# A change to a kernel

A Trainium2 kernel in raw Bass. Each change is traced through the code before it is run; then its result is given, and at the end why.

## The inputs

From the reference program:

~~~python
D_MODEL = 1024
BATCH = 1
SEQ = 1024
DEPTH = 1
CHUNK = 64
Q_BLOCK = 128
MLA_HEADS = 8
QK_NOPE_DIM = 64
QK_ROPE_DIM = 32
QK_HEAD_DIM = QK_NOPE_DIM + QK_ROPE_DIM
V_HEAD_DIM = 64
MLA_WIDTH = MLA_HEADS * V_HEAD_DIM
Q_LORA_RANK = 256
KV_LORA_RANK = 128
ROPE_THETA = 10000.0
RNN_WIDTH = 512
RNN_BLOCKS = 8
RNN_BLOCK_DIM = RNN_WIDTH // RNN_BLOCKS
CONV_WIDTH = 4
LRU_C = 8.0
MIX_WIDTH = MLA_WIDTH + RNN_WIDTH
IN_SPLITS = (Q_LORA_RANK, KV_LORA_RANK, QK_ROPE_DIM, MLA_WIDTH, RNN_WIDTH, RNN_WIDTH)
IN_WIDTH = sum(IN_SPLITS)
NORM_EPS = 1e-6
kernel_name = "hymba_mla_rglru_chunk_causal"
_drawn_inputs = setup_inputs
def setup_inputs(seed: int = 0) -> dict:
    key = jax.random.key(seed)
    ks = jax.random.split(key, 20)
    f32 = jnp.float32
    def w(k, shape, fan_in):
        return jax.random.normal(k, shape, f32) * (fan_in ** -0.5)
    def gain(k, shape):
        return 1.0 + 0.05 * jax.random.normal(k, shape, f32)
    def bias(k, shape):
        return 0.01 * jax.random.normal(k, shape, f32)
    u = jax.random.uniform(ks[13], (DEPTH, RNN_WIDTH), f32, 0.9, 0.999)
    base = u ** (1.0 / LRU_C)
    lru_param = jnp.log(base) - jnp.log1p(-base)
    return {
        "x": jax.random.normal(ks[0], (BATCH, SEQ, D_MODEL), f32),
        "norm_in_g": gain(ks[1], (DEPTH, D_MODEL)),
        "w_in": w(ks[2], (DEPTH, D_MODEL, IN_WIDTH), D_MODEL),
        "q_norm_g": gain(ks[3], (DEPTH, Q_LORA_RANK)),
        "w_q_b": w(ks[4], (DEPTH, Q_LORA_RANK, MLA_HEADS * QK_HEAD_DIM), Q_LORA_RANK),
        "kv_norm_g": gain(ks[5], (DEPTH, KV_LORA_RANK)),
        "w_kv_b": w(ks[6], (DEPTH, KV_LORA_RANK, MLA_HEADS * (QK_NOPE_DIM + V_HEAD_DIM)), KV_LORA_RANK),
        "conv_w": w(ks[7], (DEPTH, CONV_WIDTH, RNN_WIDTH), CONV_WIDTH),
        "conv_b": bias(ks[8], (DEPTH, RNN_WIDTH)),
        "w_rg_a": w(ks[9], (DEPTH, RNN_BLOCKS, RNN_BLOCK_DIM, RNN_BLOCK_DIM), RNN_BLOCK_DIM),
        "b_rg_a": bias(ks[10], (DEPTH, RNN_WIDTH)),
        "w_rg_x": w(ks[11], (DEPTH, RNN_BLOCKS, RNN_BLOCK_DIM, RNN_BLOCK_DIM), RNN_BLOCK_DIM),
        "b_rg_x": bias(ks[12], (DEPTH, RNN_WIDTH)),
        "lru_param": lru_param,
        "out_norm_mla_g": gain(ks[14], (DEPTH, MLA_WIDTH)),
        "out_norm_rnn_g": gain(ks[15], (DEPTH, RNN_WIDTH)),
        "w_out": w(ks[16], (DEPTH, MIX_WIDTH, D_MODEL), MIX_WIDTH),
        "final_norm_g": gain(ks[17], (D_MODEL,)),
    }
def setup_inputs(seed=0):
    import zlib
    import numpy as np
    out = dict(_drawn_inputs(seed))
    spreads = {}
    factors = {'q_norm_g': 3.41,
     'b_rg_a': 42.146,
     'b_rg_x': 34.144,
     'out_norm_mla_g': 3.356,
     'out_norm_rnn_g': 3.01}
    for name, (base, spread) in spreads.items():
        noise = np.random.default_rng([zlib.crc32(name.encode()), seed]).standard_normal(out[name].shape)
        drawn = base * np.exp(spread * noise) if base else spread * noise
        out[name] = __import__('jax').numpy.asarray(drawn.astype(out[name].dtype))
    for name, factor in factors.items():
        out[name] = (out[name] * factor).astype(out[name].dtype)
    return out
~~~

## The kernel

This version passes the check below. Parts that the changes do not touch are left out, as marked.

~~~python
import concourse.bass as bass
from concourse import mybir
F32 = mybir.dt.float32
F32R = mybir.dt.float32r
BF16 = mybir.dt.bfloat16
ALU = mybir.AluOpType
ACT = mybir.ActivationFunctionType
AX = mybir.AxisListType
P = 128
SEQ, D = 1024, 1024
NT = SEQ // P
KD = D // P
HALF = 512
H, NOPE, ROPE, VD = 8, 64, 32, 64
QK = NOPE + ROPE
QR, KVR = 256, 128
LAT = QR + KVR + ROPE
RNN = 512
NC = RNN // P
EPS = 1e-6
SCALE = float(QK) ** -0.5
MASKED = -2.0 ** 127
COL_GM, COL_X, COL_GR = LAT, LAT + RNN, LAT + 2 * RNN
CHUNKS = [("x", c, COL_X + P * c) for c in range(NC)] + \
         [("gr", c, COL_GR + P * c) for c in range(NC)] + \
         [("gm", c, COL_GM + P * c) for c in range(NC)]
def attention_steps():
    steps = [("V", 0, i) for i in range(4)] + [("K", 0, 0), ("K", 0, 1), ("Q", 0, 0), ("Q", 0, 1)]
    steps += [("S", 0, t) for t in range(4)]
    late = None
    for h in range(H):
        for g in range(2):
            n, keys = 2 * h + g, 4 * g + 4
            between = [[] for _ in range(keys)]
            if g == 0:
                for j in range(4):
                    between[j] += [("S", h, 4 + j)]
                if h % 2 == 0 and h + 2 < H:
                    between[1] += [("K", h // 2 + 1, 0)]
                    between[3] += [("K", h // 2 + 1, 1)]
            elif h + 1 < H:
                between[1] += [("Q", h + 1, 0)]
                between[3] += [("Q", h + 1, 1)]
                for j in range(4):
                    between[4 + j] += [("S", h + 1, j)]
            if late is not None:
                between[0] += [("C", late)]
            if h == 4 and g == 0:
                steps += [("V", 1, 0), ("V", 1, 1)]
                between[0] += [("V", 1, 2)]
                between[2] += [("V", 1, 3)]
            steps += [("T", n, 0)]
            for j in range(keys):
                if j + 1 < keys:
                    steps += [("T", n, j + 1)]
                steps += between[j]
                steps += [("PV", n, j)]
            steps += [("Y", n)]
            late = n
    return steps + [("C", late)]
def build(nc, a, out):
    KB = 1024
    base = (nc.sbuf_base + 31) // 32 * 32
    def at(name, shape, off, dt=F32):
        return nc.alloc_sbuf_tensor_at(name, shape, dt, offset=base + int(off))
    off = [0]
    def small(name, shape, dt=F32):
        n = 4 if dt != BF16 else 2
        for s in shape[1:]:
            n *= s
        t = at(name, shape, off[0], dt)
        off[0] += (n + 31) // 32 * 32
        return t
    trig = small("trig", [P, SEQ])
    ident = small("ident", [P, P])
# ... lines 76 to 101 left out
    nmax = small("nmax", [P, H * NT])
    bias_s = small("bias_s", [P, H * NT])
# ... lines 104 to 113 left out
    R2 = R1 + 50.5 * KB
# ... lines 115 to 122 left out
    hT_h = at("hT_h", [P, KD, SEQ], R2, F32R)
    hT_l = at("hT_l", [P, KD, SEQ], R2 + 32 * KB, F32R)
    cw_h = [at(f"cw_h{i}", [P, KD, P], R2 + (64 + 4 * i) * KB, F32R) for i in range(2)]
    cw_l = [at(f"cw_l{i}", [P, KD, P], R2 + (72 + 4 * i) * KB, F32R) for i in range(2)]
# ... lines 127 to 149 left out
    kh = at("kh", [P, 4, SEQ], R2, F32R)
    kl = at("kl", [P, 4, SEQ], R2 + 16 * KB, F32R)
    qh = at("qh", [P, SEQ], R2 + 32 * KB, F32R)
    ql = at("ql", [P, SEQ], R2 + 36 * KB, F32R)
    qt = [at(f"qt{i}", [P, HALF], R2 + (40 + 2 * i) * KB) for i in range(2)]
    vv = at("vv", [P, NT, 4, P], R2 + 44 * KB, F32R)
    probs = [at("probs0", [P, 4, HALF], R2 + 76 * KB), at("probs1", [P, 4, SEQ], R2 + 60 * KB)]
    slot4 = [B0, B0 + 4 * KB, B0 + 8 * KB, B0 + 12 * KB, R1, R1 + 4 * KB, R1 + 8 * KB, R1 + 12 * KB]
    wr_h = [at(f"wr_h{c}", [P, D], slot4[c], F32R) for c in range(NC)]
    wr_l = [at(f"wr_l{c}", [P, D], slot4[4 + c], F32R) for c in range(NC)]
    slot4 = [B0 + 16 * KB, B0 + 20 * KB, R1 + 16 * KB, R1 + 20 * KB, R2, R2 + 4 * KB, R2 + 16 * KB, R2 + 20 * KB]
    yr_h = [at(f"yr_h{c}", [P, SEQ], slot4[c], F32R) for c in range(NC)]
    yr_l = [at(f"yr_l{c}", [P, SEQ], slot4[4 + c], F32R) for c in range(NC)]
# ... lines 163 to 171 left out
    ps = nc.alloc_psum_tensor("ps", [P, 8, HALF], F32)
    def f32(ap):
        return ap.bitcast(F32)
    from contextlib import ExitStack
    ctx = ExitStack()
    def sem(name):
        return ctx.enter_context(nc.semaphore(name))
# ... lines 179 to 200 left out
    z_ready = sem("z_ready")
# ... lines 202 to 216 left out
    sig_ready = sem("sig_ready")
# ... lines 218 to 238 left out
    s_ready = sem("s_ready")
    max_ready = sem("max_ready")
    p_ready = sem("p_ready")
    pt_ready = sem("pt_ready")
    pthi_ready = sem("pthi_ready")
    ptlo_ready = sem("ptlo_ready")
    pv_done = sem("pv_done")
# ... lines 246 to 270 left out
    USE_LAT, USE_CHUNK = 0, 4
    USE_Q, USE_KV = USE_CHUNK + len(CHUNKS), USE_CHUNK + len(CHUNKS) + 2
    USE_WR, USE_WM = USE_KV + 1, USE_KV + 1 + NC
# ... lines 274 to 276 left out
    def raw_landed(use):
        return raw_in[use % 2], 16 * sum(raw_parts.get(u, 1) for u in range(use % 2, use + 1, 2))
    def split_of(use):
        return raw_split[use % 2], use // 2 + 1
    def passes(hi_a, lo_a, hi_b, lo_b):
        return ((hi_a, hi_b), (hi_a, lo_b), (lo_a, hi_b))
    def z_bank(m):
        return ps[:, 4 + m % 4, :]
    def z_use(c, half):
        return NT + 2 * c + half
    steps = attention_steps()
    MISC = [s for s in steps if s[0] in "VKQC"]
    FIRST_MISC = 8
    misc_no = {s: i for i, s in enumerate(MISC)}
    s_no = {s: i for i, s in enumerate(s for s in steps if s[0] == "S")}
    t_no = {("T",) + s[1:]: i for i, s in enumerate(s for s in steps if s[0] == "T")}
    q_no = {s: i for i, s in enumerate(s for s in steps if s[0] == "Q")}
    def misc_bank(i):
        return 4 + i % 4 if i < FIRST_MISC else 7
    def misc_before(i):
        if i < 4:
            return 0
        return i - 3 if i < FIRST_MISC else i
    def query_tiles(n, j):
        return max(0, j - 4 * (n % 2))
    uses = [("R", 0)] + [u for t in range(NT) for u in ([("R", t + 1)] if t + 1 < NT else []) + [("M", t)]]
    def out_banks(kind, t):
        b = 2 * (uses.index((kind, t)) % 3)
        return ps[:, b:b + 2, :].rearrange("p b n -> p (b n)")
    block = ctx.enter_context(nc.Block())
    @block.sync
    def _(sp_):
        def load(t, src, s):
            sp_.dma_start(t, src).then_inc(s, 16)
        def x_load(t):
            if t >= 3:
                sp_.wait_ge(xT_ready, 2 * (t - 3) + 2)
            load(xst[t % 3][:, :], x_t[t], x_in[t % 3])
        def raw_load(use):
            dst = raw[use % 2]
            if use >= 2:
                sp_.wait_ge(*split_of(use - 2))
            s = raw_in[use % 2]
            if use < USE_CHUNK:
# ... lines 321 to 382 left out
    N_CONST = 2 + 2 + 6 + 1
    @block.tensor
    def _(pe):
        def transpose_h(t):
            pe.wait_ge(h_ready, t + 1)
            for b in range(2):
                if t >= 1:
                    pe.wait_ge(hlo_ready, 2 * (t - 1) + b + 1)
                for k in range(4):
                    mm = pe.transpose(ps[:, b, P * k:P * k + P], xst[t % 3][:, P * (4 * b + k):P * (4 * b + k) + P], ident[:, :])
                mm.then_inc(xT_ready, 1)
        def z_free(m):
            if m < 4:
                return
            u = m - 4
            if u < NT:
                pe.wait_ge(latn_ready, u + 1)
            else:
                kind, c, _ = CHUNKS[(u - NT) // 2]
                if kind == "x":
                    pe.wait_ge(xpad_ready, u - NT + 1)
                else:
                    pe.wait_ge(gate_done, u - NT - 2 * NC + 1)
        def latents(t):
            z_free(t)
            for b in range(2):
                pe.wait_ge(hlo_ready, 2 * t + b + 1)
                for k in range(4 * b, 4 * b + 4):
                    if t == 0 and k % 2 == 0:
                        pe.wait_ge(*split_of(USE_LAT + k // 2))
                    for n, (l, r) in enumerate(passes(hT_h, hT_l, lat_w_h, lat_w_l)):
                        mm = pe.matmul(z_bank(t)[:, 0:LAT], l[:, k, P * t:P * t + P], r[:, k, :],
                                       start=(k == 0 and n == 0), stop=(k == KD - 1 and n == 2))
            mm.then_inc(z_ready, 1)
        def transpose_latents(t):
            pe.wait_ge(latn_ready, t + 1)
            pe.wait_ge(zstat_ready, t + 1)
            if t >= 1:
                pe.wait_ge(latlo_ready, t)
            for k in range(3):
                pe.transpose(ps[:, 2, P * k:P * k + P], latn[t % 2][:, P * k:P * k + P], ident[:, :])
            pe.transpose(ps[:, 2, 3 * P:4 * P], krs[t % 2][:, :], ident[:, :]).then_inc(latT_ready, 1)
        def chunk(c):
            pe.wait_ge(*split_of(USE_CHUNK + c))
            for half in range(2):
                m = z_use(c, half)
                z_free(m)
                for k in range(KD):
                    for n, (l, r) in enumerate(passes(cw_h[c % 2], cw_l[c % 2], hT_h, hT_l)):
                        mm = pe.matmul(z_bank(m), l[:, k, :], r[:, k, HALF * half:HALF * half + HALF],
                                       start=(k == 0 and n == 0), stop=(k == KD - 1 and n == 2))
                mm.then_inc(z_ready, 1)
        def gates(c):
            if c == 0:
                pe.wait_ge(gw_ready, 1)
            pe.wait_ge(xrs_ready, c + 1)
            for g in range(2):
                for half in range(2):
                    u = 4 * c + 2 * g + half
                    if u >= 2:
                        pe.wait_ge(sig_ready, u - 1)
                    elif u == 0:
                        pe.wait_ge(latlo_ready, NT)
                    for n, (l, r) in enumerate(passes(gw_h, gw_l, xr_h, xr_l)):
                        mm = pe.matmul(ps[:, 2 + u % 2, :], l[:, g, c, :], r[:, HALF * half:HALF * half + HALF],
                                       start=(n == 0), stop=(n == 2))
                    mm.then_inc(gate_ready, 1)
        pe.wait_ge(first_in, 32)
        transpose_h(0)
        for t in range(NT):
            if t + 1 < NT:
                transpose_h(t + 1)
            latents(t)
            if t >= 1:
                transpose_latents(t - 1)
        transpose_latents(NT - 1)
        for c in range(len(CHUNKS)):
            chunk(c)
            if 2 <= c < 2 + NC:
                gates(c - 2)
        pe.wait_ge(hsq_summed, NC - 1)
        for t in range(NT):
            mm = pe.matmul(ps[:, 0, t:t + 1], sq_sum[:, P * t:P * t + P], one_col[:, :], start=True, stop=True)
        mm.then_inc(ssr_ready, 1)
        def misc(step):
            i = misc_no[step]
            if misc_before(i):
                pe.wait_ge(misc_done, misc_before(i))
# ... lines 471 to 474 left out
            if i == 0:
                for use in range(USE_Q, USE_KV + 1):
                    pe.wait_ge(*split_of(use))
            if kind == "V":
                _, half, part = step
# ... lines 480 to 496 left out
            else:
                _, n_item = step
                pe.wait_ge(yT_copied, n_item + 1)
                for tt in range(4):
                    mm = pe.matmul(bank[:, VD * tt:VD * tt + VD], yTs[:, P * tt:P * tt + P], stack[:, :],
                                   start=(tt == 0), stop=True, skip_group_check=True)
            mm.then_inc(misc_ready, 1)
        def scores(h, t):
            k = s_no[("S", h, t)]
            pe.wait_ge(q_ready, 2 * h + 1 + t // 4)
            pe.wait_ge(misc_done, misc_no[("K", h // 2, t // 4)] + 1)
            if h == 0:
                pe.wait_ge(krope_ready, 1)
            elif h < 4:
                pe.wait_ge(krope_copied, 2 * h)
            if k >= 2:
                pe.wait_ge(p_ready, k - 1)
            elif k == 0:
                pe.wait_ge(ssr_copied, 1)
            else:
                pe.wait_ge(sig_ready, 4 * NC)
            n_keys = P * (t + 1)
            chunks = [(0, min(HALF, n_keys))] + ([(HALF, n_keys)] if n_keys > HALF else [])
            q0 = P * t
            b0 = 2 * (k % 2)
            kslot = 2 * (h // 2 % 2) + h % 2
            for n, (q, ks) in enumerate(((qh, (kh, kl)), (ql, (kh,)))):
                for m, kk in enumerate(ks):
                    for c, (lo, hi) in enumerate(chunks):
                        mm = pe.matmul(ps[:, b0 + c, 0:hi - lo], q[0:QK, q0:q0 + P], kk[0:QK, kslot, lo:hi],
                                       start=(n == 0 and m == 0), stop=(n == 1), skip_group_check=True)
                if n == 0:
                    c = len(chunks) - 1
                    pe.matmul(ps[:, b0 + c, n_keys - 64 - chunks[c][0]:n_keys - chunks[c][0]], half_rows[:, :],
                              masked[:, :], start=False, stop=False, skip_group_check=True)
            mm.then_inc(s_ready, 1)
        def transpose_probs(n, j):
            h, g = divmod(n, 2)
            u = t_no[("T", n, j)]
            if j == 0:
                pe.wait_ge(p_ready, s_no[("S", h, 4 * g + 3)] + 1)
            if u >= 2:
                pe.wait_ge(ptlo_ready, u - 1)
            elif u == 0:
                pe.wait_ge(misc_done, FIRST_MISC)
            for tt in range(query_tiles(n, j), 4):
                mm = pe.transpose(ps[:, 4 + u % 2, P * tt:P * tt + P], probs[g][:, tt, P * j:P * j + P], ident[:, :])
            mm.then_inc(pt_ready, 1)
        def pv(n, j):
            h, g = divmod(n, 2)
            u = t_no[("T", n, j)]
            pe.wait_ge(ptlo_ready, u + 1)
            if j == 0:
                pe.wait_ge(misc_done, misc_no[("V", h // 4, 1 if g == 0 else 3)] + 1)
                if n >= 1:
                    pe.wait_ge(yT_copied, n)
            c0 = P * query_tiles(n, j)
            for m, pt in enumerate((pth, ptl)):
                mm = pe.matmul(ps[:, 6, c0:HALF], vv[:, j, h % 4, :], pt[u % 2][:, c0:HALF],
                               start=(j == 0 and m == 0), stop=(j == 4 * g + 3 and m == 1), skip_group_check=True)
            mm.then_inc(pv_done, 1)
        for step in steps:
            if step[0] in "VKQC":
# ... lines 560 to 566 left out
        def transpose_y(t):
            pe.wait_ge(misc_done, len(MISC))
            if t >= 2:
                pe.wait_ge(ymf_ready, t - 1)
            for b in range(NC):
                mm = pe.transpose(ps[:, 6 + t % 2, P * b:P * b + P], ynat[:, t, P * b:P * b + P], ident[:, :])
            mm.then_inc(ymT_ready, 1)
        def project(kind, t, ys_h, ys_l, w_h, w_l):
            i = uses.index((kind, t))
            if i >= 3:
                k, tb = uses[i - 3]
                pe.wait_ge(r_added if k == "R" else m_added, tb + 1)
            elif i == 0:
                pe.wait_ge(p_ready, H * NT)
                pe.wait_ge(ptlo_ready, len(t_no))
            b0 = 2 * (i % 3)
            for c in range(NC):
                if kind == "R" and t == 0:
                    pe.wait_ge(*split_of(USE_WR + c))
                    pe.wait_ge(yr_lo, c + 1)
                if kind == "M" and t == 0:
# ... lines 588 to 593 left out
        def project_r(t):
            project("R", t, lambda c: yr_h[c][:, P * t:P * t + P], lambda c: yr_l[c][:, P * t:P * t + P], wr_h, wr_l)
        def project_m(t):
            pe.wait_ge(ymlo_ready, t + 1)
            project("M", t, lambda c: ym_h[t % 2][:, c, :], lambda c: ym_l[t % 2][:, c, :], wm_h, wm_l)
# ... lines 599 to 606 left out
    def _(act):
        def split_latent_weights(k):
            s, v = raw_landed(USE_LAT + k)
            act.wait_ge(s, v)
            act.activation(lat_w_h[:, 2 * k:2 * k + 2, :], raw[k % 2][:, 0:2 * LAT].rearrange("p (k n) -> p k n", k=2),
                           ACT.Copy).then_inc(latw_hi, 1)
        def square_x(t):
            act.wait_ge(x_in[t % 3], 16 * (t // 3 + 1))
            if t >= 3:
                act.wait_ge(ssqx_ready, t - 2)
            act.activation(junk[t % 3], xst[t % 3][:, :], ACT.Square, accum_out=ssq_x[:, t:t + 1]).then_inc(ssqx_ready, 1)
        def h_hi(t):
            for b in range(2):
                act.wait_ge(xT_ready, 2 * t + b + 1)
                act.activation(hT_h[:, 4 * b:4 * b + 4, P * t:P * t + P],
                               ps[:, b, :].rearrange("p (k n) -> p k n", k=4), ACT.Copy).then_inc(hhi_ready, 1)
        def latent_stats(t):
            act.wait_ge(z_ready, t + 1)
            z = z_bank(t)
            unused = yrT[:, :, :].rearrange("p c n -> p (c n)")[:, (QR + KVR) * t:(QR + KVR) * (t + 1)]
            act.activation(unused[:, 0:QR], z[:, 0:QR], ACT.Square, accum_out=ssq_z[:, t, 0:1])
            act.activation(unused[:, QR:], z[:, QR:QR + KVR], ACT.Square, accum_out=ssq_z[:, t, 1:2])
            if t >= 2:
                act.wait_ge(latT_ready, t - 1)
            kr = krs[t % 2]
            act.activation(kr[:, 64:96], z[:, QR + KVR:LAT], ACT.Copy)
            act.activation(kr[:, 96:112], z[:, QR + KVR + 16:LAT], ACT.Copy)
            act.activation(kr[:, 112:128], z[:, QR + KVR:QR + KVR + 16], ACT.Copy).then_inc(zstat_ready, 1)
        def latents_hi(t):
            act.wait_ge(latT_ready, t + 1)
            act.activation(latT_h[:, :, P * t:P * t + P], ps[:, 2, 0:3 * P].rearrange("p (k n) -> p k n", k=3),
                           ACT.Copy).then_inc(lathi_ready, 1)
# ... lines 639 to 645 left out
        act.wait_ge(sp_in, 1)
        act.activation(sp[:, 2, :], sp[:, 1, :], ACT.Exp, scale=-1.0).then_inc(lru_exp, 1)
        for i in range(1, NT + 3):
            if 2 <= i < NT:
# ... lines 650 to 656 left out
        def gate_sigmoid(c, g):
            dst, bias = ((ra, bias_a), (iu, bias_x))[g]
            for half in range(2):
                u = 4 * c + 2 * g + half
                act.wait_ge(gate_ready, u + 1)
                if c >= 1 and half == 0:
                    act.wait_ge(scan_done, c)
                act.activation(dst[:, HALF * half:HALF * half + HALF], ps[:, 2 + u % 2, :], ACT.Sigmoid,
                               bias=bias[:, c:c + 1]).then_inc(sig_ready, 1)
        def decay(c):
            act.wait_ge(sig_ready, 4 * c + 4)
            if c == 0:
                act.wait_ge(sp_ready, 1)
            if c >= 1:
                act.wait_ge(yr_done, c)
            act.activation(mh[:, :], ra[:, :], ACT.Exp, scale=sp16[:, c:c + 1]).then_inc(exp_ready, 1)
            act.activation(ra[:, :], ra[:, :], ACT.Exp, scale=sp8[:, c:c + 1]).then_inc(exp_ready, 1)
            act.wait_ge(min_ready, c + 1)
            act.activation(mh[:, :], mh[:, :], ACT.Sqrt, bias=1.0).then_inc(sqrt_ready, 1)
        def square_h(c):
            act.wait_ge(scan_done, c + 1)
            if c >= 2:
                act.wait_ge(hsq_summed, c - 1)
            act.activation(sq_sum[:, :] if c == 0 else hsq[:, :], mh[:, :], ACT.Square).then_inc(hsq_ready, 1)
        def chunk_out(c):
            kind, cc, _ = CHUNKS[c]
            for half in range(2):
                m = z_use(c, half)
                act.wait_ge(z_ready, m + 1)
                if kind == "x":
                    if cc >= 1 and half == 0:
                        act.wait_ge(conv_done, cc)
                    if cc == 0 and half == 0:
                        act.wait_ge(latlo_ready, NT)
                    act.activation(xpad[:, 3 + HALF * half:3 + HALF * half + HALF], z_bank(m), ACT.Copy).then_inc(xpad_ready, 1)
                else:
                    u = 2 * (c - NC) + half
                    if u >= 2:
                        act.wait_ge(gate_done, u - 1)
                    act.activation(sg[u % 2][:, :], z_bank(m), ACT.Sigmoid).then_inc(sg_ready, 1)
        for c in range(len(CHUNKS)):
            if 3 <= c < 3 + NC:
# ... lines 699 to 703 left out
            if 3 <= c < 3 + NC:
                decay(c - 3)
        act.wait_ge(z_ready, NT + 2 * len(CHUNKS))
        act.activation(kh[64:96, 0, :], kpe[64:96, :], ACT.Copy).then_inc(krope_hi, 1)
        def misc_hi(step):
            i = misc_no[step]
            kind = step[0]
            bank = ps[:, misc_bank(i), :]
            if kind == "C":
                return
            act.wait_ge(misc_ready, i + 1)
            if kind == "V":
                _, half, part = step
                if half == 1 and part == 0:
                    act.wait_ge(pv_done, t_no[("T", 7, 7)] + 1)
                act.activation(vv[:, 2 * part:2 * part + 2, :, 0:VD],
                               bank.rearrange("p (j h d) -> p j h d", j=2, h=4), ACT.Copy).then_inc(mhi_ready, 1)
            elif kind == "K":
                _, pair, half = step
                if pair >= 2:
                    act.wait_ge(s_ready, s_no[("S", 2 * pair - 3, 7)] + 1)
                c = slice(HALF * half, HALF * half + HALF)
                act.activation(kh[0:64, 2 * (pair % 2), c], bank[0:64, :], ACT.Copy)
                act.activation(kh[0:64, 2 * (pair % 2) + 1, c], bank[64:128, :], ACT.Copy).then_inc(mhi_ready, 1)
            else:
                _, h, half = step
                if h >= 1:
                    act.wait_ge(s_ready, s_no[("S", h - 1, 7)] + 1)
                c = slice(HALF * half, HALF * half + HALF)
                act.activation(qh[0:64, c], bank[0:64, :], ACT.Copy).then_inc(mhi_ready, 1)
        def exponentials(h, t):
            k = s_no[("S", h, t)]
            g, tt = divmod(t, 4)
            act.wait_ge(max_ready, k + 1)
            if h >= 1 and tt == 0:
                n = 2 * (h - 1) + g
                act.wait_ge(pt_ready, t_no[("T", n, 4 * g + 3)] + 1)
            b0 = 2 * (k % 2)
            n_keys = P * (t + 1)
            act.activation(probs[g][:, tt, 0:n_keys], ps[:, b0:b0 + 2, :].rearrange("p b n -> p (b n)")[:, 0:n_keys],
                           ACT.Exp, bias=bias_s[:, NT * h + t:NT * h + t + 1], scale=SCALE,
                           accum_out=rsum[:, NT * h + t:NT * h + t + 1]).then_inc(p_ready, 1)
        def probs_hi(n, j):
            u = t_no[("T", n, j)]
            act.wait_ge(pt_ready, u + 1)
            if u >= 2:
                act.wait_ge(pv_done, u - 1)
            c0 = P * query_tiles(n, j)
            act.activation(pth[u % 2][:, c0:HALF], ps[:, 4 + u % 2, c0:HALF], ACT.Copy).then_inc(pthi_ready, 1)
        def copy_y(n):
            act.wait_ge(pv_done, t_no[("T", n, 4 * (n % 2) + 3)] + 1)
            if n >= 1:
                act.wait_ge(misc_ready, misc_no[("C", n - 1)] + 1)
            act.activation(yTs[:, :], ps[:, 6, :], ACT.Copy).then_inc(yT_copied, 1)
        for step in steps:
            if step[0] in "VKQC":
                misc_hi(step)
            elif step[0] == "S":
                exponentials(*step[1:])
            elif step[0] == "T":
                probs_hi(*step[1:])
            elif step[0] == "Y":
                copy_y(*step[1:])
        def split_wm(c):
            s, v = raw_landed(USE_WM + c)
            act.wait_ge(s, v)
            act.activation(wm_h[c][:, :], raw[(USE_WM + c) % 2][:, :], ACT.Copy).then_inc(wm_hi, 1)
        def square_y(t):
            act.wait_ge(misc_done, len(MISC))
            if t >= 2:
                act.wait_ge(ssm_ready, t - 1)
            act.activation(trig[:, HALF * (t % 2):HALF * (t % 2) + HALF], ynat[:, t, :], ACT.Square, accum_out=ssq_m[:, t:t + 1]).then_inc(ssm_ready, 1)
        def y_hi(t):
            act.wait_ge(ymf_ready, t + 1)
            if t >= 2:
                act.wait_ge(m_ready, t - 1)
            act.activation(ym_h[t % 2][:, :, :], ymf[:, :, :], ACT.Copy).then_inc(ymhi_ready, 1)
        act.wait_ge(pt_ready, len(t_no))
        act.wait_ge(pv_done, len(t_no))
        for c in range(NC):
            split_wm(c)
# ... lines 785 to 787 left out
        def square_out(t):
            act.wait_ge(m_added, t + 1)
            if t >= 4:
                act.wait_ge(sso_ready, t - 3)
            act.activation(yrT[:, t % 4, :], xres[t % 4][:, :], ACT.Square, accum_out=ssq_o[:, t:t + 1]).then_inc(sso_ready, 1)
# ... lines 793 to 802 left out
    def _(dve):
        own = [0]
        def after(ins):
            own[0] += 1
            ins.then_inc(dve_own, 1)
            dve.wait_ge(dve_own, own[0])
        def split_latent_weights(k):
            dve.wait_ge(latw_hi, k + 1)
            r = raw[k % 2][:, 0:2 * LAT].rearrange("p (k n) -> p k n", k=2)
            dve.tensor_tensor(lat_w_l[:, 2 * k:2 * k + 2, :], r, f32(lat_w_h[:, 2 * k:2 * k + 2, :]), ALU.subtract)\
               .then_inc(raw_split[k % 2], 1)
        def normalise_x(t):
            dve.wait_ge(rstdx_ready, t + 1)
            x = xst[t % 3]
            dve.scalar_tensor_tensor(x[:, :], x[:, :], rstd_x[:, t:t + 1], g_in_row[:, :], ALU.mult, ALU.mult)\
               .then_inc(h_ready, 1)
        def h_lo(t):
            for b in range(2):
                dve.wait_ge(hhi_ready, 2 * t + b + 1)
                dve.tensor_tensor(hT_l[:, 4 * b:4 * b + 4, P * t:P * t + P], ps[:, b, :].rearrange("p (k n) -> p k n", k=4),
                                  f32(hT_h[:, 4 * b:4 * b + 4, P * t:P * t + P]), ALU.subtract).then_inc(hlo_ready, 1)
        def normalise_latents(t):
            dve.wait_ge(rstdz_ready, t + 1)
            if t >= 2:
                dve.wait_ge(latT_ready, t - 1)
            z = z_bank(t)
            dve.scalar_tensor_tensor(latn[t % 2][:, 0:QR], z[:, 0:QR], rstd_z[:, t, 0:1], g_lat_row[:, 0:QR], ALU.mult, ALU.mult)
            dve.scalar_tensor_tensor(latn[t % 2][:, QR:], z[:, QR:QR + KVR], rstd_z[:, t, 1:2], g_lat_row[:, QR:],
                                     ALU.mult, ALU.mult).then_inc(latn_ready, 1)
        def latents_lo(t):
            c = slice(P * t, P * t + P)
            dve.wait_ge(lathi_ready, t + 1)
            dve.tensor_tensor(latT_l[:, :, c], ps[:, 2, 0:3 * P].rearrange("p (k n) -> p k n", k=3),
                              f32(latT_h[:, :, c]), ALU.subtract)
            kr = ps[:, 2, 3 * P:4 * P]
            dve.tensor_tensor(rope_t[64:96, :], kr[96:128, :], trig[96:128, c], ALU.mult)
            dve.tensor_tensor(kpe[64:96, c], kr[64:96, :], trig[64:96, c], ALU.mult).then_inc(kpe_half, 1)
            dve.wait_ge(kpe_half, t + 1)
            dve.tensor_tensor(kpe[64:96, c], kpe[64:96, c], rope_t[64:96, :], ALU.add).then_inc(latlo_ready, 1)
        def softplus_start():
            after(dve.tensor_scalar(sp[:, 0, :], lru[:, :], -1.0, None, ALU.mult))
            dve.tensor_tensor(sp[:, 1, :], lru[:, :], sp[:, 0, :], ALU.max).then_inc(sp_in, 1)
# ... lines 845 to 886 left out
        def convolve(c):
            dve.wait_ge(xpad_ready, 2 * c + 2)
            if c == 1:
                dve.wait_ge(gw_ready, 1)
            y = xr[c]
            after(dve.tensor_scalar(y, xpad[:, 3:3 + SEQ], conv_w[:, 3, c:c + 1], conv_b[:, c:c + 1], ALU.mult, ALU.add))
            for k in range(2, 0, -1):
                after(dve.scalar_tensor_tensor(y, xpad[:, k:k + SEQ], conv_w[:, k, c:c + 1], y, ALU.mult, ALU.add))
            dve.scalar_tensor_tensor(y, xpad[:, 0:SEQ], conv_w[:, 0, c:c + 1], y, ALU.mult, ALU.add).then_inc(conv_done, 1)
        def gated_input(c):
            dve.wait_ge(sig_ready, 4 * c + 4)
            dve.wait_ge(conv_done, c + 1)
            dve.tensor_tensor(iu[:, :], iu[:, :], xr[c], ALU.mult)
            dve.wait_ge(exp_ready, 2 * c + 1)
            dve.tensor_scalar(mh[:, :], mh[:, :], 1.0, -1.0, ALU.min, ALU.mult).then_inc(min_ready, 1)
        def recur(c):
            dve.wait_ge(sqrt_ready, c + 1)
            after(dve.memset(mh[:, 0:1], 1.0))
            after(dve.scalar_tensor_tensor(iu[:, :], mh[:, :], 1e-6, iu[:, :], ALU.max, ALU.mult))
            dve.wait_ge(exp_ready, 2 * c + 2)
            dve.tensor_tensor_scan(mh[:, :], ra[:, :], iu[:, :], 0.0, ALU.mult, ALU.add).then_inc(scan_done, 1)
        def gate_out(c):
            kind, cc, _ = CHUNKS[c]
            dst, gain = (yrT, g_rnn) if kind == "gr" else (gmT, g_mla)
            for half in range(2):
                u = 2 * (c - NC) + half
                dve.wait_ge(sg_ready, u + 1)
                dve.scalar_tensor_tensor(dst[:, cc, HALF * half:HALF * half + HALF], z_bank(z_use(c, half)),
                                         gain[:, cc:cc + 1], sg[u % 2][:, :], ALU.mult, ALU.mult).then_inc(gate_done, 1)
        def gate_h(c):
            dve.wait_ge(scan_done, c + 1)
            dve.wait_ge(hsq_ready, c + 1)
            dve.wait_ge(gate_done, 2 * c + 2)
            dve.tensor_tensor(yrT[:, c, :], yrT[:, c, :], mh[:, :], ALU.mult).then_inc(yr_done, 1)
# ... lines 921 to 937 left out
        def misc_lo(step):
# ... lines 939 to 941 left out
            if kind == "C":
                _, n = step
                h, g = divmod(n, 2)
                r = slice(NT * h + 4 * g, NT * h + 4 * g + 4)
                dve.wait_ge(p_ready, s_no[("S", h, 4 * g + 3)] + 1)
                after(dve.reciprocal(rinv[:, r], rsum[:, r]))
                dve.wait_ge(misc_ready, i + 1)
# ... lines 949 to 974 left out
                dve.wait_ge(misc_done, i + 1)
                dve.tensor_tensor(qt[1][64:96, :], qt[1][64:96, :], qt[0][64:96, :], ALU.add).then_inc(qrot_ready, 1)
        def row_max(h, t):
            k = s_no[("S", h, t)]
            i = NT * h + t
            dve.wait_ge(s_ready, k + 1)
            b0 = 2 * (k % 2)
            after(dve.tensor_reduce(nmax[:, i:i + 1], ps[:, b0:b0 + 2, :].rearrange("p b n -> p (b n)")[:, 0:P * (t + 1)],
                                    AX.X, ALU.max))
            dve.tensor_scalar(bias_s[:, i:i + 1], nmax[:, i:i + 1], -SCALE, None, ALU.mult).then_inc(max_ready, 1)
        def probs_lo(n, j):
            u = t_no[("T", n, j)]
            dve.wait_ge(pthi_ready, u + 1)
            c0 = P * query_tiles(n, j)
            dve.tensor_tensor(ptl[u % 2][:, c0:HALF], ps[:, 4 + u % 2, c0:HALF], f32(pth[u % 2][:, c0:HALF]), ALU.subtract)\
               .then_inc(ptlo_ready, 1)
        for step in steps:
# ... lines 992 to 997 left out
        def split_wm(c):
            dve.wait_ge(wm_hi, c + 1)
            u = (USE_WM + c) % 2
            dve.tensor_tensor(wm_l[c][:, :], raw[u][:, :], f32(wm_h[c][:, :]), ALU.subtract).then_inc(raw_split[u], 1)
        def y_gate(t):
            dve.wait_ge(ymT_ready, t + 1)
            if t >= 1:
                dve.wait_ge(ymlo_ready, t)
            dve.tensor_tensor(ymf[:, :, :], ps[:, 6 + t % 2, :].rearrange("p (c n) -> p c n", c=NC),
                              gmT[:, :, P * t:P * t + P], ALU.mult).then_inc(ymf_ready, 1)
        def y_lo(t):
            dve.wait_ge(ymhi_ready, t + 1)
            dve.tensor_tensor(ym_l[t % 2][:, :, :], ymf[:, :, :], f32(ym_h[t % 2][:, :, :]), ALU.subtract).then_inc(ymlo_ready, 1)
        def add_r(t):
            dve.wait_ge(r_ready, t + 1)
            dve.wait_ge(rstdr_ready, 1)
            dve.wait_ge(res_in[t % 4], 16 * (t // 4 + 1))
            dve.scalar_tensor_tensor(xres[t % 4][:, :], out_banks("R", t), rstd_r[:, t:t + 1],
                                     xres[t % 4][:, :], ALU.mult, ALU.add).then_inc(r_added, 1)
        def add_m(t):
            dve.wait_ge(m_ready, t + 1)
            dve.wait_ge(rstdm_ready, t + 1)
            dve.wait_ge(r_added, t + 1)
            dve.scalar_tensor_tensor(xres[t % 4][:, :], out_banks("M", t), rstd_m[:, t:t + 1],
                                     xres[t % 4][:, :], ALU.mult, ALU.add).then_inc(m_added, 1)
        def finish(t):
            dve.wait_ge(rstdo_ready, t + 1)
            if t == 0:
                dve.wait_ge(fg_in, 16)
            if t >= 2:
                dve.wait_ge(out_done[t % 2], 16 * (t // 2))
            dve.scalar_tensor_tensor(ost[t % 2][:, :], xres[t % 4][:, :], rstd_o[:, t:t + 1], fg_row[:, :], ALU.mult, ALU.mult)\
               .then_inc(o_ready, 1)
# ... lines 1031 to 1049 left out
        def after(ins):
            own[0] += 1
            ins.then_inc(pool_own, 1)
            pool.wait_ge(pool_own, own[0])
        def rstd(dst, ssq, n, scale, ready):
            if scale is None:
                after(pool.tensor_tensor(dst, ssq, inv_n[:, :], ALU.mult))
                after(pool.tensor_scalar(dst, dst, 1.0, EPS, ALU.mult, ALU.add))
            else:
                after(pool.tensor_scalar(dst, ssq, scale, EPS, ALU.mult, ALU.add))
            pool.tensor_tensor(dst, dst, minus_half[:, 0:n], ALU.pow).then_inc(ready, 1)
        def split(hi, lo, src, hi_sem, count):
            pool.tensor_scalar(hi, src, 1.0, 0.0, ALU.mult, ALU.add).then_inc(hi_sem, 1)
            pool.wait_ge(hi_sem, count)
            return pool.tensor_tensor(lo, src, f32(hi), ALU.subtract)
        def split_chunk(c):
            use = USE_CHUNK + c
            s, v = raw_landed(use)
            pool.wait_ge(s, v)
            if c >= 2:
                pool.wait_ge(z_ready, z_use(c - 2, 1) + 1)
            src = raw[use % 2][:, :].rearrange("p (k n) -> p k n", k=KD)
            split(cw_h[c % 2][:, :, :], cw_l[c % 2][:, :, :], src, cw_hi, c + 1).then_inc(raw_split[use % 2], 1)
        def rstd_x_of(t):
            pool.wait_ge(ssqx_ready, t + 1)
            rstd(rstd_x[:, t:t + 1], ssq_x[:, t:t + 1], 1, 1.0 / D, rstdx_ready)
        def rstd_z_of(t):
            pool.wait_ge(zstat_ready, t + 1)
            rstd(rstd_z[:, t, :], ssq_z[:, t, :], 2, None, rstdz_ready)
# ... lines 1079 to 1094 left out
        def split_xr(c):
            pool.wait_ge(conv_done, c + 1)
            if c >= 1:
                pool.wait_ge(gate_ready, 4 * c)
            split(xr_h[:, :], xr_l[:, :], xr[c], xr_hi_done, c + 1).then_inc(xrs_ready, 1)
        def sum_squares(c):
            pool.wait_ge(hsq_ready, c + 1)
            if c >= 2:
                pool.wait_ge(hsq_summed, c - 1)
            pool.tensor_tensor(sq_sum[:, :], sq_sum[:, :], hsq[:, :], ALU.add).then_inc(hsq_summed, 1)
# ... lines 1105 to 1163 left out
_INS = ["x", "norm_in_g", "w_in", "q_norm_g", "w_q_b", "kv_norm_g", "w_kv_b", "conv_w", "conv_b", "w_rg_a",
        "b_rg_a", "w_rg_x", "b_rg_x", "lru_param", "out_norm_mla_g", "out_norm_rnn_g", "w_out", "final_norm_g"]
def _constants():
    import numpy as np
    eye = np.eye(P, dtype=np.float32)
    pos = np.arange(SEQ, dtype=np.float32)
    inv_freq = np.float32(10000.0) ** (-np.arange(0, ROPE, 2, dtype=np.float32) / np.float32(ROPE))
    ang = (pos[:, None] * inv_freq[None, :].astype(np.float32)).astype(np.float32)
    cos, sin = np.cos(ang).T, np.sin(ang).T
    trig = np.concatenate([cos, cos, -sin, sin]).astype(np.float32)
    return {"ident": eye, "stack": np.concatenate([eye[:VD, :VD], eye[:VD, :VD]]), "trig": trig}
def kernel(**inputs):
# ... lines 1176 to 1181 left out
    for name, value in [(n, inputs[n]) for n in _INS] + list(_constants().items()):
        v = _np.ascontiguousarray(value)
        arrays[f"in_{name}_dram"] = v
        args[name] = nc.dram_tensor(f"in_{name}_dram", v.shape, _mybir.dt.from_np(v.dtype), kind="ExternalInput").ap()
    out = nc.dram_tensor("out_0_dram", (1, SEQ, D), _mybir.dt.float32, kind="ExternalOutput").ap()
# ... lines 1187 to 1190 left out
~~~

## The check

Each version is built for the chip and then run in the instruction-level simulator with its race detector on. The run must end, and the outputs must be finite and agree with the reference within bounds. A version can fail by a data race, a semaphore race, a deadlock, NaN or inf, wrong values, a read of memory that it has not written, or a refusal by the build. The simulator fills memory that was never written with NaN and refuses most reads of bytes that still belong to an earlier tile.

## Change 1, to the kernel above

~~~diff
--- before.py
+++ after.py
@@ -25,39 +25,53 @@
          [("gr", c, COL_GR + P * c) for c in range(NC)] + \
          [("gm", c, COL_GM + P * c) for c in range(NC)]
 def attention_steps():
-    steps = [("V", 0, i) for i in range(4)] + [("K", 0, 0), ("K", 0, 1), ("Q", 0, 0), ("Q", 0, 1)]
-    steps += [("S", 0, t) for t in range(4)]
-    late = None
+    steps = [("Q", 0, 0), ("K", 0, 0), ("Q", 0, 1), ("K", 0, 1), ("V", 0, 0)]
+    for t in range(3):
+        steps += [("S", 0, t), ("V", 0, t + 1)]
+    steps += [("S", 0, t) for t in range(3, 6)]
     for h in range(H):
-        for g in range(2):
-            n, keys = 2 * h + g, 4 * g + 4
-            between = [[] for _ in range(keys)]
-            if g == 0:
-                for j in range(4):
-                    between[j] += [("S", h, 4 + j)]
-                if h % 2 == 0 and h + 2 < H:
-                    between[1] += [("K", h // 2 + 1, 0)]
-                    between[3] += [("K", h // 2 + 1, 1)]
-            elif h + 1 < H:
-                between[1] += [("Q", h + 1, 0)]
-                between[3] += [("Q", h + 1, 1)]
-                for j in range(4):
-                    between[4 + j] += [("S", h + 1, j)]
-            if late is not None:
-                between[0] += [("C", late)]
-            if h == 4 and g == 0:
-                steps += [("V", 1, 0), ("V", 1, 1)]
-                between[0] += [("V", 1, 2)]
-                between[2] += [("V", 1, 3)]
-            steps += [("T", n, 0)]
+        n = 2 * h
+        first, second = [[] for _ in range(4)], [[] for _ in range(8)]
+        first[0] += [("S", h, 6)]
+        if h:
+            first[1] += [("C", n - 1)]
+        first[1] += [("S", h, 7)]
+        second[1] += [("C", n)]
+        if h + 1 < H:
+            first[2] += [("Q", h + 1, 0)]
+            first[3] += [("Q", h + 1, 1)]
+            for t, j in enumerate((3, 4, 4, 5, 6, 7)):
+                second[j] += [("S", h + 1, t)]
+        if h % 2 == 0 and h + 2 < H:
+            second[0] += [("K", h // 2 + 1, 0)]
+            second[2] += [("K", h // 2 + 1, 1)]
+        if h == 3:
+            for p in range(3):
+                second[2 * p + 2] += [("V", 1, p)]
+        if h == 4:
+            first[0] += [("V", 1, 3)]
+        for item, between in ((n, first), (n + 1, second)):
+            keys = len(between)
+            steps += [("T", item, 0)]
             for j in range(keys):
                 if j + 1 < keys:
-                    steps += [("T", n, j + 1)]
+                    steps += [("T", item, j + 1)]
                 steps += between[j]
-                steps += [("PV", n, j)]
-            steps += [("Y", n)]
-            late = n
-    return steps + [("C", late)]
+                steps += [("PV", item, j)]
+            steps += [("Y", item)]
+    return steps + [("C", 2 * H - 1)]
+def scores_after_transposes(steps):
+    start = steps.index(("T", 0, 0))
+    order, held = steps[:start], []
+    for step in steps[start:]:
+        if step[0] == "S":
+            held += [step]
+        else:
+            order += [step]
+            if step[0] == "T":
+                order += held
+                held = []
+    return order + held
 def build(nc, a, out):
     KB = 1024
     base = (nc.sbuf_base + 31) // 32 * 32
@@ -153,7 +167,11 @@
     ql = at("ql", [P, SEQ], R2 + 36 * KB, F32R)
     qt = [at(f"qt{i}", [P, HALF], R2 + (40 + 2 * i) * KB) for i in range(2)]
     vv = at("vv", [P, NT, 4, P], R2 + 44 * KB, F32R)
-    probs = [at("probs0", [P, 4, HALF], R2 + 76 * KB), at("probs1", [P, 4, SEQ], R2 + 60 * KB)]
+    probs, off[0] = {}, R2 + 60 * KB
+    for t in range(NT):
+        for i in range(2 if t in (4, 5) else 1):
+            probs[t, i] = at(f"probs{t}_{i}", [P, P * (t + 1)], off[0])
+            off[0] += 4 * P * (t + 1)
     slot4 = [B0, B0 + 4 * KB, B0 + 8 * KB, B0 + 12 * KB, R1, R1 + 4 * KB, R1 + 8 * KB, R1 + 12 * KB]
     wr_h = [at(f"wr_h{c}", [P, D], slot4[c], F32R) for c in range(NC)]
     wr_l = [at(f"wr_l{c}", [P, D], slot4[4 + c], F32R) for c in range(NC)]
@@ -297,6 +315,14 @@
         if i < 4:
             return 0
         return i - 3 if i < FIRST_MISC else i
+    SCORE_BANK = (0, 1, 2, 3, 0, 2, 0, 2)
+    def scores_before(h, t):
+        return max(0, NT * h + (-1, -1, 0, 0, 2, 4, 5, 6)[t])
+    def tile_scores(t):
+        b = SCORE_BANK[t]
+        return ps[:, b:b + 2, :].rearrange("p b n -> p (b n)")[:, 0:P * (t + 1)] if t >= 4 else ps[:, b, 0:P * (t + 1)]
+    def tile_probs(h, t):
+        return probs[t, h % 2 if t in (4, 5) else 0]
     def query_tiles(n, j):
         return max(0, j - 4 * (n % 2))
     uses = [("R", 0)] + [u for t in range(NT) for u in ([("R", t + 1)] if t + 1 < NT else []) + [("M", t)]]
@@ -422,16 +448,16 @@
             for k in range(3):
                 pe.transpose(ps[:, 2, P * k:P * k + P], latn[t % 2][:, P * k:P * k + P], ident[:, :])
             pe.transpose(ps[:, 2, 3 * P:4 * P], krs[t % 2][:, :], ident[:, :]).then_inc(latT_ready, 1)
-        def chunk(c):
-            pe.wait_ge(*split_of(USE_CHUNK + c))
-            for half in range(2):
-                m = z_use(c, half)
-                z_free(m)
-                for k in range(KD):
-                    for n, (l, r) in enumerate(passes(cw_h[c % 2], cw_l[c % 2], hT_h, hT_l)):
-                        mm = pe.matmul(z_bank(m), l[:, k, :], r[:, k, HALF * half:HALF * half + HALF],
-                                       start=(k == 0 and n == 0), stop=(k == KD - 1 and n == 2))
-                mm.then_inc(z_ready, 1)
+        def chunk(c, half):
+            if half == 0:
+                pe.wait_ge(*split_of(USE_CHUNK + c))
+            m = z_use(c, half)
+            z_free(m)
+            for k in range(KD):
+                for n, (l, r) in enumerate(passes(cw_h[c % 2], cw_l[c % 2], hT_h, hT_l)):
+                    mm = pe.matmul(z_bank(m), l[:, k, :], r[:, k, HALF * half:HALF * half + HALF],
+                                   start=(k == 0 and n == 0), stop=(k == KD - 1 and n == 2))
+            mm.then_inc(z_ready, 1)
         def gates(c):
             if c == 0:
                 pe.wait_ge(gw_ready, 1)
@@ -439,12 +465,12 @@
             for g in range(2):
                 for half in range(2):
                     u = 4 * c + 2 * g + half
-                    if u >= 2:
-                        pe.wait_ge(sig_ready, u - 1)
+                    if u >= 4:
+                        pe.wait_ge(sig_ready, u - 3)
                     elif u == 0:
                         pe.wait_ge(latlo_ready, NT)
                     for n, (l, r) in enumerate(passes(gw_h, gw_l, xr_h, xr_l)):
-                        mm = pe.matmul(ps[:, 2 + u % 2, :], l[:, g, c, :], r[:, HALF * half:HALF * half + HALF],
+                        mm = pe.matmul(ps[:, u % 4, :], l[:, g, c, :], r[:, HALF * half:HALF * half + HALF],
                                        start=(n == 0), stop=(n == 2))
                     mm.then_inc(gate_ready, 1)
         pe.wait_ge(first_in, 32)
@@ -455,12 +481,15 @@
             latents(t)
             if t >= 1:
                 transpose_latents(t - 1)
-        transpose_latents(NT - 1)
         for c in range(len(CHUNKS)):
-            chunk(c)
+            chunk(c, 0)
+            if c == 0:
+                transpose_latents(NT - 1)
+            chunk(c, 1)
             if 2 <= c < 2 + NC:
                 gates(c - 2)
         pe.wait_ge(hsq_summed, NC - 1)
+        pe.wait_ge(sig_ready, 4 * NC)
         for t in range(NT):
             mm = pe.matmul(ps[:, 0, t:t + 1], sq_sum[:, P * t:P * t + P], one_col[:, :], start=True, stop=True)
         mm.then_inc(ssr_ready, 1)
@@ -509,16 +538,14 @@
                 pe.wait_ge(krope_ready, 1)
             elif h < 4:
                 pe.wait_ge(krope_copied, 2 * h)
-            if k >= 2:
-                pe.wait_ge(p_ready, k - 1)
-            elif k == 0:
+            if scores_before(h, t):
+                pe.wait_ge(p_ready, scores_before(h, t))
+            elif t == 0:
                 pe.wait_ge(ssr_copied, 1)
-            else:
-                pe.wait_ge(sig_ready, 4 * NC)
             n_keys = P * (t + 1)
             chunks = [(0, min(HALF, n_keys))] + ([(HALF, n_keys)] if n_keys > HALF else [])
             q0 = P * t
-            b0 = 2 * (k % 2)
+            b0 = SCORE_BANK[t]
             kslot = 2 * (h // 2 % 2) + h % 2
             for n, (q, ks) in enumerate(((qh, (kh, kl)), (ql, (kh,)))):
                 for m, kk in enumerate(ks):
@@ -534,13 +561,13 @@
             h, g = divmod(n, 2)
             u = t_no[("T", n, j)]
             if j == 0:
-                pe.wait_ge(p_ready, s_no[("S", h, 4 * g + 3)] + 1)
+                pe.wait_ge(p_ready, NT * h + 4 * g + 4)
             if u >= 2:
                 pe.wait_ge(ptlo_ready, u - 1)
             elif u == 0:
                 pe.wait_ge(misc_done, FIRST_MISC)
             for tt in range(query_tiles(n, j), 4):
-                mm = pe.transpose(ps[:, 4 + u % 2, P * tt:P * tt + P], probs[g][:, tt, P * j:P * j + P], ident[:, :])
+                mm = pe.transpose(ps[:, 4 + u % 2, P * tt:P * tt + P], tile_probs(h, 4 * g + tt)[:, P * j:P * j + P], ident[:, :])
             mm.then_inc(pt_ready, 1)
         def pv(n, j):
             h, g = divmod(n, 2)
@@ -661,7 +688,7 @@
                 act.wait_ge(gate_ready, u + 1)
                 if c >= 1 and half == 0:
                     act.wait_ge(scan_done, c)
-                act.activation(dst[:, HALF * half:HALF * half + HALF], ps[:, 2 + u % 2, :], ACT.Sigmoid,
+                act.activation(dst[:, HALF * half:HALF * half + HALF], ps[:, u % 4, :], ACT.Sigmoid,
                                bias=bias[:, c:c + 1]).then_inc(sig_ready, 1)
         def decay(c):
             act.wait_ge(sig_ready, 4 * c + 4)
@@ -714,8 +741,8 @@
             act.wait_ge(misc_ready, i + 1)
             if kind == "V":
                 _, half, part = step
-                if half == 1 and part == 0:
-                    act.wait_ge(pv_done, t_no[("T", 7, 7)] + 1)
+                if half == 1:
+                    act.wait_ge(pv_done, t_no[("T", 7, 2 * part + 1)] + 1)
                 act.activation(vv[:, 2 * part:2 * part + 2, :, 0:VD],
                                bank.rearrange("p (j h d) -> p j h d", j=2, h=4), ACT.Copy).then_inc(mhi_ready, 1)
             elif kind == "K":
@@ -728,20 +755,16 @@
             else:
                 _, h, half = step
                 if h >= 1:
-                    act.wait_ge(s_ready, s_no[("S", h - 1, 7)] + 1)
+                    act.wait_ge(s_ready, s_no[("S", h - 1, 4 * half + 3)] + 1)
                 c = slice(HALF * half, HALF * half + HALF)
                 act.activation(qh[0:64, c], bank[0:64, :], ACT.Copy).then_inc(mhi_ready, 1)
         def exponentials(h, t):
             k = s_no[("S", h, t)]
-            g, tt = divmod(t, 4)
             act.wait_ge(max_ready, k + 1)
-            if h >= 1 and tt == 0:
-                n = 2 * (h - 1) + g
-                act.wait_ge(pt_ready, t_no[("T", n, 4 * g + 3)] + 1)
-            b0 = 2 * (k % 2)
-            n_keys = P * (t + 1)
-            act.activation(probs[g][:, tt, 0:n_keys], ps[:, b0:b0 + 2, :].rearrange("p b n -> p (b n)")[:, 0:n_keys],
-                           ACT.Exp, bias=bias_s[:, NT * h + t:NT * h + t + 1], scale=SCALE,
+            before = h - (2 if t in (4, 5) else 1)
+            if before >= 0:
+                act.wait_ge(pt_ready, t_no[("T", 2 * before + t // 4, t)] + 1)
+            act.activation(tile_probs(h, t)[:, :], tile_scores(t), ACT.Exp, bias=bias_s[:, NT * h + t:NT * h + t + 1], scale=SCALE,
                            accum_out=rsum[:, NT * h + t:NT * h + t + 1]).then_inc(p_ready, 1)
         def probs_hi(n, j):
             u = t_no[("T", n, j)]
@@ -755,7 +778,7 @@
             if n >= 1:
                 act.wait_ge(misc_ready, misc_no[("C", n - 1)] + 1)
             act.activation(yTs[:, :], ps[:, 6, :], ACT.Copy).then_inc(yT_copied, 1)
-        for step in steps:
+        for step in scores_after_transposes(steps):
             if step[0] in "VKQC":
                 misc_hi(step)
             elif step[0] == "S":
@@ -978,9 +1001,7 @@
             k = s_no[("S", h, t)]
             i = NT * h + t
             dve.wait_ge(s_ready, k + 1)
-            b0 = 2 * (k % 2)
-            after(dve.tensor_reduce(nmax[:, i:i + 1], ps[:, b0:b0 + 2, :].rearrange("p b n -> p (b n)")[:, 0:P * (t + 1)],
-                                    AX.X, ALU.max))
+            after(dve.tensor_reduce(nmax[:, i:i + 1], tile_scores(t), AX.X, ALU.max))
             dve.tensor_scalar(bias_s[:, i:i + 1], nmax[:, i:i + 1], -SCALE, None, ALU.mult).then_inc(max_ready, 1)
         def probs_lo(n, j):
             u = t_no[("T", n, j)]
~~~

### Trace

1. The hunks, in order.
 - `attention_steps`: a new order of Q, K, V, S, T, PV, C, Y. `scores_after_transposes` delays S steps behind the next T.
 - `probs`: ten triangular tiles from `R2 + 60 * KB`, with two copies for t = 4, 5; reuses `off[0]`.
 - `SCORE_BANK`, `scores_before`, `tile_scores`, `tile_probs`: PSUM banks 0-3 per query tile.
 - `chunk(c, half)`: split by halves, with `transpose_latents(NT - 1)` moved between the halves of chunk 0.
 - `gates` and `gate_sigmoid`: banks `u % 4`. A `sig_ready` wait of 16 now precedes the ssr matmuls.
 - `scores`, `transpose_probs`: new `p_ready` counts and operands.
 - ACT: V waits per part, Q waits per half, exp waits per tile, and the loop uses the delayed order. DVE `row_max` reads `tile_scores`.

2. Space and names. Tile t takes 512(t+1) bytes, and 512·36 = 18432. The second copies add 2560 + 3072, giving 24064 bytes, so the range is R2+60 to R2+83.5 KiB. The old two tensors covered 60 to 84 KiB. `vv` is 16 KiB from 44 and ends at 60. `at` applies `int` to the float offset. `off[0]` is overwritten; lines 163 to 171 are left out, so a later `small` call cannot be excluded, though the shown late tiles use `at` with explicit offsets. Earlier tenants (hT_l up to 64, cw up to 80) are finished for PE before ACT passes `act.wait_ge(z_ready, NT + 2 * len(CHUNKS))`.

3. Gates. Does u = 4 overwrite an unread bank? Gate u waits for `sig_ready` u-3, so gate 4 waits for 1, the sigmoid of u = 0 on the same bank. Gate 15 waits for 12, covering u = 11 on bank 3. Banks 0, 1 held the h transposes, and `latents` waited for every `hlo_ready`. Bank 2's latents are covered by `latlo_ready` NT at u = 0. The added wait of 16 frees all four banks before ssr, replacing the removed wait at k = 1.

4. The moved latent transpose. Chunk (0,0) has m = 8, bank 4. `z_free` gives u = 4 and `latn_ready` 5, behind the stats of tile 4. Tile 7 is in bank 7, so the still pending normalisation is untouched. Could PE stall? ACT's `chunk_out(0)` waits for `latlo_ready` 8, but PE reaches transpose 7 without needing that output. `split_chunk(0)` shows only raw-landing waits. The Pool issue order is left out. No cycle is visible.

5. Score banks. Counts for head h are 8h + (-1,-1,0,0,2,4,5,6), clamped at 0.
 - h = 0: tiles 0-3 take banks 0-3 unguarded by `p_ready`. Bank 0 has `ssr_copied`; banks 1-3 have sig 16. Tile 4 (banks 0,1) waits for 2, tile 5 (banks 2,3) for 4, tile 6 for 5 (tile 4 read), tile 7 for 6 (tile 5 read).
 - h = 1: tiles 0, 1 wait for 7, meaning tile 6 of head 0 has been read; tiles 2, 3 wait for 8, tile 7 read.
 - h = 7: tile 7 waits for 62, the exp of (7,5).
 The exp follows `max_ready`, so DVE's read is covered too. S steps remain in 8h+t order (0-5 early, then 6, 7), so the counts match `s_no`. The Trainium skill's PSUM page describes collisions per bank and quadrant, and each of these waits is at bank level.

6. The opening. MISC is Q00, K00, Q01, K01, V00..V03 = 0..7, so `FIRST_MISC = 8` still fits. V00 (bank 4) waits for `misc_done` 1, V03 (bank 7) for 4. S(0,0) needs `misc_done` 2 and `q_ready` 1. S(0,4) needs K01 (4) and `q_ready` 2, both issued earlier. T(0,0) waits for 8 before banks 4, 5 are retaken. Part of `misc` and of `misc_lo` is left out, including the rope writes of q.

7. Can the delayed ACT order deadlock? For h = 0, PE issues T0, T1, S6, PV0, T2, S7, PV1, T3, Q10, PV2, Q11, PV3. ACT does T0, T1, T2, exp 6, T3, exp 7, Q10, Q11, Y. S7 needs 6, already given by the opening exps. T(1,0) needs 8, given after T3.
 Second item: S(1,0) follows T4, S(1,1), S(1,2) follow T5, S(1,3) follows T6, S(1,4) follows T7. ACT does exp 0 after T5, exps 1, 2 after T6, exp 3 after T7. S(1,4) needs 10 (exp 1), released by T6, already issued. S(1,5) needs 12 (exp 3), released by T7, already issued. Then S(1,6), after T(2,1) on PE, needs 13: exp 4 follows T(2,0), also issued. ACT's Y before it needs only PV(1,7) and C(0), both earlier on PE.

8. Misc placed after held S steps. At h = 3, between T(7,5) and T(7,6) stand S(4,1), S(4,2), V(1,1). ACT does V(1,1) before those exps. PE needs only 31 and 32 for the two scores, both old, so V(1,1) is reached. At j = 6, S(4,4) needs 34, exp (4,1), which ACT does after T(7,6), ahead of V(1,2). At h = 4, S(4,6) needs 37, exp (4,4), released by T(8,0) before V(1,3). No cycle.

9. Overwrites of `vv`. V(1,p) replaces key tiles 2p, 2p+1 and waits for PV(7,2p+1). V(1,0) is issued after PV(7,1), V(1,1) after PV(7,3), V(1,2) after PV(7,5), and V(1,3) in the next head after PV(7,7). PV(8,0) waits for V(1,1), PV(9,0) for V(1,3).

10. Q and K. Q(h+1,0) waits for S(h,3), the last reader of query columns 0-511. Q(h+1,1) waits for S(h,7), issued in `first[1]`, earlier. K of pair 2 at h = 2 waits for S(1,7). `ql` writes are in left-out lines.

11. Probability reuse. Tile t is read by T(n,j) for j ≤ t, hence T(n,t) last. exp(h,t) waits for `t_no[("T", 2 * before + t // 4, t)] + 1`. exp(1,0) waits for T(0,0), exp(1,6) for T(1,6), exp(2,4) for T(1,4). All precede on PE. Column slices end at 128(j+1) ≤ 128(t+1), so nothing unwritten is read. T starts wait for 8h+4 or 8h+8, which cover the four tiles.

12. C and Y. copy_y(n) needs C(n-1): C(0) is in `second[1]` of n = 1, C(1) in `first[1]` of n = 2, C(14) in n = 15, all before the matching Y. PV(n,0) waits for `yT_copied` n, and ACT does Y(n-1) before T(n,0). The final C(15) closes the list.

13. Forecast. No printed line gives a fault. The riskiest access is exp writing the single-copy probability tiles while transposes of the preceding head run; the per-tile `pt_ready` wait closes it. Next is the score on banks 0,1 at t = 4, closed by `p_ready` 8h+2. Residual doubt lies in left-out late tenants of the old `probs` range and in the reuse of `off[0]`. A pass is expected.

Verdict before the run: it passes the check (chance of passing: 83 in 100).

### Result

The version passed the check.

## Why change 1 passed

A near version deadlocked:

~~~text
DeadlockException: Deadlock detected!
simulate(): machine quiescent with 46 timeline(s) still parked — deadlock:
  core 0 I-1434: parked on SemWait { wait: SyncWait { sync_type: semaphore, id: 170, ant_name: Some("p_ready"), wait_mode: sem_ge_imm, wait_value: Some(2), wait_reg: None }, receive_overhead_ns: 29 }
  core 0 I-261: parked on SemWait { wait: SyncWait { sync_type: semaphore, id: 109, ant_name: Some("raw_split1"), wait_mode: sem_ge_imm, wait_value: Some(10), wait_reg: None }, receive_overhead_ns: 0 }
[cut]
~~~

From that version to this one:

~~~diff
--- before.py
+++ after.py
@@ -62,6 +62,7 @@
     return steps + [("C", 2 * H - 1)]
 def scores_after_transposes(steps):
-    order, held = [], []
-    for step in steps:
+    start = steps.index(("T", 0, 0))
+    order, held = steps[:start], []
+    for step in steps[start:]:
         if step[0] == "S":
             held += [step]
~~~

The likeliest break was ACT's delayed order at the opening. PE issues S(0,0) to S(0,5) before T(0,0). S(0,4) reuses banks 0 and 1, and `scores_before(0, 4)` is 2, so it waits for `p_ready` 2: two exponentials must finish before any transpose of probabilities is issued.

`start = steps.index(("T", 0, 0))` with `order, held = steps[:start], []` leaves the opening exponentials in place, and only later S steps are held.

The near version held every S step. ACT then came to `probs_hi(0, 0)`, waiting for `pt_ready` 1, ahead of exponential 0. PE stood at S(0,4), ahead of T(0,0), so each waited on the other. The message's `p_ready` wait of 2 fits: among the printed waits only S(0,4) asks for that value. That I-1434 is this matmul is likely, since the message names no engine. The `raw_split1` wait of 10 is likely a downstream consequence.

After the opening, each held exponential that a score needs is released by a T issued earlier on PE: S(1,4) needs 10, released by T(1,6), and S(1,6) needs 13, released by T(2,0). The rule, from the code and the message: an engine's program order must not place a wait ahead of the work that its own producer needs.

On a chip. No chip run of this version is shown, and a pass in the simulator leaves that open.

The trace in hindsight. The forecast was right. Step 7 decided it: "S7 needs 6, already given by the opening exps" relies on the kept opening, but the slice `steps[:start]` is never quoted, S(0,4)'s wait is not run against ACT's order, and step 13 ranks other risks higher.

Two statements are false. Step 4, "shows only raw-landing waits": `split` also has `pool.wait_ge(hi_sem, count)`, here `cw_hi` 1 from Pool itself, harmless. Step 8, "PE needs only 31 and 32": `scores` also waits for `q_ready` 9 and for K(2,0) in `misc_done`, both issued earlier.

Steps 2, 4, 6 and 10 leaned on left-out lines. The pass settles, for the simulator, the doubts about reused `off[0]`, late tenants and the moved latent transpose.

To carry over. When one engine's step list is reordered behind another's, run the opening by hand: check that the first reuse of a bank does not wait for work now queued behind a wait on an instruction that its waiter has yet to issue.
